# Two-layer gated transformer trunk with forgetting and sliding-window attention

A Trainium2 kernel in Tile, and a series of changes to it. Each change is traced through the code, then its result is given.

The kernel runs a forgetting-attention layer, a sliding-window layer and a final norm over 256 tokens, with activations and weights each split into a high and a low F32R part so that three products stand for one fp32 matmul. Weight pieces stream through "wraw" and "w" slots; `block` multiplies one piece for one half of a `Unit` into PSUM and calls `tick` as it goes. Attention work is queued with `after(steps, fn)` and issued between those matmuls, which are kept in program order on TensorE. Eight PSUM banks are shared by "acc" (two 2-bank slots), "S" (one 2-bank slot) and "T" (two 1-bank slots). Tile dependencies and slot releases order the engines and the DMAs.

## The inputs

The reference program's inputs, by name, type and shape:

~~~text
x: float32 [1, 256, 2048]
norm_g: float32 [2, 2048]
fox_w_in: float32 [1, 2048, 8224]
fox_b_f: float32 [1, 32]
fox_w_out: float32 [1, 2048, 2048]
swa_w_in: float32 [1, 2048, 4608]
swa_sinks: float32 [1, 32]
swa_w_out: float32 [1, 2048, 2048]
final_g: float32 [2048]
~~~

## The kernel

This version passes the check below.

~~~python
from contextlib import ExitStack
import numpy as np
import concourse.bass as bass
import concourse.tile as tile
from concourse import mybir
from concourse.masks import make_identity
from concourse._compat import with_exitstack
F32 = mybir.dt.float32
F32R = mybir.dt.float32r
AF = mybir.ActivationFunctionType
ALU = mybir.AluOpType
AX = mybir.AxisListType
P = 128
S = 256
D = 2048
KT = D // P
H = 32
HD = 64
KVH = 4
ROT = 16
EPS = 1e-6
HP = 200
WARM = 7
V_PARTS = (1, (1, 1), 1, 2, 2, 3, 3, 2)
QK_PARTS = (1, (1, 1), 1, 2, 2, 4, 4)
NORM0 = 74
FORGET = 8
FORGOT = 22
SINK = 8
BIAS = 14
SCALE_DUE = 8
FOX_DUE = ((21, 51), (51, 82), 111)
FOX_ODD = ((21, 51), (51, 82), 118)
FOX_FIRST = ((58, 94, 14, 32), (75, 109), 125)
FOX_NEXT = ((26, 54), (56, 86), 116)
SWA_DUE = ((35, 64), (52, 80), 90)
SECOND = 10
HALVES = 2
QBUFS = 1
KBUFS = 1
WBUFS = 5
LOOK = WBUFS - 2
NEG = -1e30
LOWEST = -3.4e38
SCALE = HD ** -0.5
@with_exitstack
def trunk(
    ctx: ExitStack,
    tc: tile.TileContext,
    xt_d: bass.AP,
    g_d: bass.AP,
    bf_d: bass.AP,
    vf_d: bass.AP,
    fox_in_d: bass.AP,
    fox_out_d: bass.AP,
    swa_in_d: bass.AP,
    swa_out_d: bass.AP,
    sink_d: bass.AP,
    rope_d: bass.AP,
    tail_g_d: bass.AP,
    out_d: bass.AP,
    tail_d: bass.AP,
):
    nc = tc.nc
    def mm(*args, **kw):
        tc.keep_in_program_order(nc.tensor.matmul(*args, **kw))
    def transpose(out, in_, ident):
        tc.keep_in_program_order(nc.tensor.transpose(out, in_, ident))
    cpool = ctx.enter_context(tc.tile_pool(name="const", bufs=1))
    g_sb = cpool.tile([P, 3, KT], F32, name="g_sb")
    nc.scalar.dma_start(out=g_sb, in_=g_d)
    big = ctx.enter_context(tc.tile_pool(name="big", bufs=1))
    wpool = ctx.enter_context(tc.tile_pool(name="weights", bufs=WBUFS))
    work = ctx.enter_context(tc.tile_pool(name="work", bufs=2))
    dram = ctx.enter_context(tc.tile_pool(name="dram", bufs=1, space=bass.MemoryType.DRAM))
    ps_acc = ctx.enter_context(tc.tile_pool(name="ps_acc", bufs=2, space=bass.MemoryType.PSUM))
    ps_s = ctx.enter_context(tc.tile_pool(name="ps_s", bufs=1, space=bass.MemoryType.PSUM))
    ps_t = ctx.enter_context(tc.tile_pool(name="ps_t", bufs=2, space=bass.MemoryType.PSUM))
    xs = big.tile([P, KT, 2, S], F32R, name="xs")
    ys = big.tile([P, KT, 2, S], F32R, name="ys")
    xT = big.tile([P, KT, S], F32, name="xT")
    clock = [0]
    due = {}
    def after(steps, fn):
        due.setdefault(clock[0] + max(steps, 1), []).append(fn)
    def tick():
        clock[0] += 1
        for fn in due.pop(clock[0], ()):
            with tc.high_priority(HP):
                fn()
    ones = cpool.tile([P, P], F32, name="ones")
    nc.vector.memset(ones, 1.0)
    warm = ps_s.tile([P, 2, 512], F32, tag="S", name="warm")[:, 0, :]
    for _ in range(WARM):
        mm(warm[:, 0:P], ones, ones, start=True, stop=True)
    def fill_where_not(ap, pattern, base, mult):
        return nc.gpsimd.affine_select(
            out=ap, in_=ap, compare_op=ALU.is_ge, fill=NEG, base=base,
            pattern=pattern, channel_multiplier=mult,
        )
    def inv_rms(sums, name, ps):
        for i, a in enumerate(sums):
            mm(ps[:, 0:S], ones, a, start=i == 0, stop=i == len(sums) - 1)
        v = cpool.tile([P, S], F32, tag="rms_v", name=f"v_{name}")
        nc.vector.tensor_scalar(v, ps[:, 0:S], 1.0 / D, EPS, op0=ALU.mult, op1=ALU.add)
        both = cpool.tile([P, S + 2], F32, tag="rms_r", name=f"r_{name}", bufs=2)
        r = both[:, 0:S]
        nc.scalar.activation(r, v, AF.Ln)
        nc.scalar.activation(r, r, AF.Exp, scale=-0.5)
        t = cpool.tile([P, S], F32, tag="rms_t", name=f"t_{name}")
        nc.vector.scalar_tensor_tensor(out=t, in0=r, scalar=-0.5, in1=r, op0=ALU.mult, op1=ALU.mult)
        nc.vector.tensor_mul(t, t, v)
        nc.vector.scalar_tensor_tensor(out=r, in0=t, scalar=1.5, in1=r, op0=ALU.add, op1=ALU.mult)
        for th in range(2):
            nc.vector.tensor_tensor_reduce(
                out=t[:, 0:P], in0=r[:, th * P : (th + 1) * P], in1=ident, scale=1.0, scalar=0.0,
                op0=ALU.mult, op1=ALU.add, accum_out=both[:, S + th : S + th + 1],
            )
        return both
    def split_x(kt, layer):
        g = g_sb[:, layer, kt : kt + 1]
        nc.scalar.activation(xs[:, kt, 0, :], xT[:, kt, :], AF.Copy, scale=g)
        nc.vector.scalar_tensor_tensor(
            out=xs[:, kt, 1, :], in0=xT[:, kt, :], scalar=g, in1=xs[:, kt, 0, :].bitcast(F32),
            op0=ALU.mult, op1=ALU.subtract,
        )
    class Unit:
        def __init__(self, pieces, kind, consume, n=256, acts=None, halves=True, stages=(), acc=None, apart=None):
            self.kind, self.consume, self.n, self.halves = kind, consume, n, halves
            self.stages, self.acc = stages, acc or (ps_acc, "acc")
            self.apart = apart
            self.acts = xs if acts is None else acts
            self.parts, kt = [], 0
            for src, sizes in pieces:
                off = 0
                for s in sizes:
                    self.parts.append((src, off, sum(sizes), kt, s))
                    off += s
                    kt += s
            assert kt == KT
            self.ps = [None, None]
    loaded = {}
    state = {}
    asked = set()
    def ask(unit, p, eng):
        src, off, total, _, _ = unit.parts[p]
        n = unit.n
        if off == 0 and (unit, p) not in asked:
            asked.add((unit, p))
            given = unit.stages[p] if p < len(unit.stages) else None
            if given is None:
                raw = wpool.tile([P, 1024], F32, tag="wraw", name="wraw", bufs=4)
            else:
                pool, tag, size, bufs = given
                raw = pool.tile([P, size], F32, tag=tag, name="wraw", bufs=bufs)
            raw = raw[:, 0 : total * n]
            if isinstance(src, tuple):
                raw = raw.rearrange("p (g k n) -> p g k n", g=2, k=total)
                for g in range(2):
                    eng.dma_start(out=raw[:, g], in_=src[g])
                raw = raw.rearrange("p g k n -> p k g n")
            else:
                raw = raw.rearrange("p (k n) -> p k n", n=n)
                eng.dma_start(out=raw, in_=src)
            unit.raw = raw
    def load(unit, p):
        src, off, _, _, s = unit.parts[p]
        n = unit.n
        ask(unit, p, nc.sync)
        raw = unit.raw[:, off : off + s, :]
        w = wpool.tile([P, 2048], F32R, tag="w", name="w")
        w = w[:, 0 : 2 * s * n].rearrange("p (k h n) -> p k h n", h=2, n=n)
        high, low = w[:, :, 0, :], w[:, :, 1, :]
        if isinstance(src, tuple):
            high, low = (a.rearrange("p k (g n) -> p k g n", g=2) for a in (high, low))
        state["split"] = nc.scalar.copy(high, raw)
        nc.vector.tensor_tensor(out=low, in0=raw, in1=high.bitcast(F32), op=ALU.subtract)
        loaded[unit, p] = w
    def block(unit, p, c):
        _, _, _, kt0, s = unit.parts[p]
        w, a = loaded[unit, p], unit.acts
        if p == 0 and (c == 0 or unit.apart):
            pool, tag, banks = unit.apart if c == 1 else (*unit.acc, 2)
            ps = pool.tile([P, banks, 512], F32, tag=tag, name="acc")
            if unit.apart:
                unit.ps[c] = ps[:, 0, :]
            else:
                unit.ps, unit.both = [ps[:, i, :] for i in range(2)], ps
        n = unit.n if unit.kind == "tok" else S
        both, ps = unit.ps[c], unit.ps[c][:, 0:n]
        cs = slice(c * P, (c + 1) * P)
        def operands(i):
            kt = kt0 + i
            if unit.kind == "tok":
                return a[:, kt, 0, cs], a[:, kt, 1, cs], w[:, i]
            return w[:, i, 0, cs], w[:, i, 1, cs], a[:, kt]
        first, last = kt0 == 0, kt0 + s == KT
        ops = [operands(i) for i in range(s)]
        def done():
            if p < len(unit.parts) - 1:
                return
            if unit.apart:
                unit.consume(c, both)
            elif c == 1 and unit.kind == "tok":
                for i in range(2):
                    unit.consume(i, unit.ps[i])
            elif c == 1:
                unit.consume(unit.both)
        def narrow():
            for i, (_, sl, mv) in enumerate(ops):
                mm(ps, sl, mv[:, 0, :], start=False, stop=last and i == s - 1)
                if i % 2:
                    tick()
            done()
        if unit.halves:
            for i, (sh, _, mv) in enumerate(ops):
                mm(both, sh, mv.rearrange("p h n -> p (h n)"), start=first and i == 0, stop=False)
                if i % 2:
                    tick()
            if s % 2:
                tick()
            return narrow
        if n == 512:
            for i, (sh, sl, mv) in enumerate(ops):
                mm(ps, sh, mv[:, 0, :], start=first and i == 0, stop=False)
                mm(ps, sh, mv[:, 1, :], start=False, stop=False)
                tick()
                mm(ps, sl, mv[:, 0, :], start=False, stop=last and i == s - 1)
                tick()
        else:
            for i, (sh, sl, mv) in enumerate(ops):
                mm(ps, sh, mv[:, 0, :], start=first and i == 0, stop=False)
                mm(ps, sl, mv[:, 0, :], start=False, stop=False)
            for i, (sh, _, mv) in enumerate(ops):
                mm(ps, sh, mv[:, 1, :], start=False, stop=last and i == s - 1)
                tick()
        done()
        return lambda: None
    def low_half(ps):
        s = work.tile([P, 2, S], F32, tag="half", name="half", bufs=HALVES)
        nc.scalar.copy(s, ps[:, :, S : 2 * S])
        return s
    def each(row):
        return row.unsqueeze(1).to_broadcast([P, 2, S])
    def quarters(src):
        return [(src[q // 2][:, q % 2 * 4 : q % 2 * 4 + 4, :], [4]) for q in range(4)]
    def whole(src, kind, consume, **kw):
        return Unit(quarters(src), kind, consume, **kw)
    def silu(z):
        e = work.tile([P, 2, S], F32, tag="gate_e", name="gate_e", bufs=1)[:, 0 : z.shape[1], :]
        nc.scalar.activation(e, z, AF.Abs)
        nc.scalar.activation(e, e, AF.Exp, scale=-1.0)
        nc.scalar.activation(e, e, AF.Ln, bias=1.0)
        nc.vector.scalar_tensor_tensor(
            out=e, in0=z, scalar=0.0, in1=e, op0=ALU.min, op1=ALU.subtract
        )
        nc.scalar.activation(e, e, AF.Exp)
        nc.vector.tensor_mul(z, z, e)
    def gate_consumer(get_r, group):
        def consume(ps):
            g = group.gt = work.tile([P, 2, S], F32, tag="gt", name="gt", bufs=3)
            nc.vector.tensor_add(g, ps[:, :, 0:S], low_half(ps))
            nc.vector.tensor_mul(g, g, each(get_r()[:, 0:S]))
            silu(g)
        return consume
    BLK = ((slice(0, P), 0), (slice(P, 3 * P), 1))
    def exps(st, nm):
        l = work.tile([P, 2, 2], F32, tag="l", name="l")
        for hh in range(2):
            for rng, qb in BLK:
                nc.scalar.activation(
                    st[:, hh, rng], st[:, hh, rng], AF.Exp,
                    bias=nm[:, qb, hh : hh + 1], accum_out=l[:, qb, hh : hh + 1],
                )
        return l
    def normalise(st, l):
        rl = work.tile([P, 2, 2], F32, tag="rl", name="rl")
        nc.vector.reciprocal(rl, l)
        for hh in range(2):
            for rng, qb in BLK:
                nc.vector.tensor_scalar_mul(st[:, hh, rng], st[:, hh, rng], rl[:, qb, hh : hh + 1])
    def fold(st, l):
        rl = work.tile([P, 2, 2], F32, tag="rl", name="rl")
        nc.vector.reciprocal(rl, l)
        first, second, third = (st[:, :, i * P : (i + 1) * P] for i in range(3))
        for hh in range(2):
            nc.scalar.mul(first[:, hh], first[:, hh], rl[:, 0, hh : hh + 1])
        nc.vector.tensor_add(second, second, third)
        for hh in range(2):
            nc.scalar.mul(second[:, hh], second[:, hh], rl[:, 1, hh : hh + 1])
    TOP, BOTTOM = slice(0, HD), slice(HD, P)
    def stack_q(t):
        q2 = work.tile([P, 2, 2, S], F32R, tag="q2", name="q2", bufs=QBUFS)
        for hh, (w, other) in enumerate(((TOP, BOTTOM), (BOTTOM, TOP))):
            nc.scalar.copy(q2[w, :, hh, :], t[w])
            nc.vector.tensor_sub(q2[other, :, hh, :], t[w], q2[w, :, hh, :].bitcast(F32))
        return [q2[:, j] for j in range(2)]
    class Pair:
        def __init__(self, j, operands, scale, soft, prepare):
            self.j, self.operands, self.scale, self.soft = j, operands, scale, soft
            self.prepare = prepare
        def early(self):
            self.bias = self.prepare()
        def product(self, out, hh, qb, keys):
            q2, kk = self.operands()
            mm(out, q2[:, hh, qb * P : (qb + 1) * P], kk[hh][:, :, 0:keys], start=True, stop=True)
        def reduce(self, high, hh, rng, qb):
            st = self.st[:, hh, rng]
            nc.vector.tensor_tensor_reduce(
                out=st, in0=high, in1=st, scale=self.scale, scalar=LOWEST,
                op0=ALU.add, op1=ALU.max, accum_out=self.mx[:, qb, hh : hh + 1],
            )
        def s(self):
            self.st = work.tile([P, 2, 3 * P], F32, tag="st", name="st")
            self.mx = work.tile([P, 2, 2], F32, tag="mx", name="mx")
            rng, qb = BLK[1]
            ps = ps_s.tile([P, 2, 512], F32, tag="S", name="ps_s")
            for hh in range(2):
                self.product(ps[:, hh], hh, qb, S)
            nc.vector.tensor_add(self.st[:, :, rng], ps[:, :, S:], self.bias[:, :, rng])
            for hh in range(2):
                self.reduce(ps[:, hh, 0:S], hh, rng, qb)
            after(self.second, self.s_first)
        def s_first(self):
            rng, qb = BLK[0]
            ps = ps_s.tile([P, 2, 512], F32, tag="S", name="ps_s")[:, 0, :]
            ps = ps.rearrange("p (h a k) -> p h a k", h=2, k=P)
            for hh in range(2):
                self.product(ps[:, hh], hh, qb, P)
            nc.vector.tensor_add(self.st[:, :, rng], ps[:, :, 1, :], self.bias[:, :, rng])
            for hh in range(2):
                self.reduce(ps[:, hh, 0, :], hh, rng, qb)
            self.soft(self.st, self.mx)
        def t(self, hh, group):
            pt = ps_t.tile([P, 512], F32, tag="T", name="pt")
            for b in range(3):
                transpose(pt[:, b * P : (b + 1) * P], self.st[:, hh, b * P : (b + 1) * P], ident)
            nc.scalar.copy(group.new_pts(self.j, hh)[:, hh, self.j, :], pt[:, 0 : 3 * P])
        def later(self, group, s, t, second=SECOND, bias=BIAS):
            self.second = second
            after(s - bias, self.early)
            after(s, self.s)
            after(t, lambda: self.t(0, group))
            after(t + 4, lambda: self.t(1, group))
    class JointPair(Pair):
        def s(self):
            self.st = work.tile([P, 2, 3 * P], F32, tag="st", name="st")
            self.mx = work.tile([P, 2, 2], F32, tag="mx", name="mx")
            ps = ps_s.tile([P, 2, 512], F32, tag="S", name="ps_s2")
            first = ps[:, :, S:].rearrange("p h (a k) -> p h a k", k=P)
            q2, kk = self.operands()
            for hh in range(2):
                self.product(first[:, hh], hh, 0, P)
            for hh in range(2):
                for part in range(2):
                    mm(
                        ps[:, hh, 0:S], q2[:, hh, P : 2 * P], kk[hh][:, part, :],
                        start=part == 0, stop=part == 1,
                    )
            (rng0, _), (rng1, _) = BLK
            nc.vector.tensor_add(self.st[:, :, rng0], first[:, :, 1, :], self.bias[:, :, rng0])
            for hh in range(2):
                self.reduce(first[:, hh, 0, :], hh, rng0, 0)
            for hh in range(2):
                nc.vector.tensor_tensor_reduce(
                    out=self.st[:, hh, rng1], in0=ps[:, hh, 0:S], in1=self.bias[:, hh, rng1],
                    scale=self.scale, scalar=LOWEST, op0=ALU.add, op1=ALU.max,
                    accum_out=self.mx[:, 1, hh : hh + 1],
                )
            self.soft(self.st, self.mx)
        def later(self, group, s, t):
            after(s, self.s)
            after(t, lambda: self.both_t(group))
        def both_t(self, group):
            pt = ps_t.tile([P, 512], F32, tag="T", name="pt_w")
            pt = pt.rearrange("p (h b k) -> p h b k", h=2, b=2)
            for hh in range(2):
                for b in range(2):
                    transpose(pt[:, hh, b, :], self.st[:, hh, b * P : (b + 1) * P], ident)
            pts = group.new_pts(self.j, 0)[:, :, self.j, :]
            nc.scalar.copy(pts[:, :, 0:P], pt[:, :, 0, :])
            nc.vector.tensor_mul(
                pts[:, :, P:].rearrange("p h (b k) -> p h b k", b=2),
                pt[:, :, 1, :].unsqueeze(2).to_broadcast([P, 2, 2, P]),
                apart.unsqueeze(1).to_broadcast([P, 2, 2, P]),
            )
    class Group:
        pts_home = work, "pts"
        def new_pts(self, j, hh):
            if j == hh == 0:
                pool, tag = self.pts_home
                self.pts = pool.tile([P, 2, 2, 3 * P], F32, tag=tag, name="pts", bufs=1)
            return self.pts
        def attend(self, kt, due, together, same):
            self.kt = kt
            for j, steps in enumerate(due[0:2]):
                self.pair(j).later(self, *steps)
            if together:
                after(due[2], lambda: self.values(together, same))
        def values(self, together, same):
            psys = []
            for G in together:
                psy = ps_t.tile([P, 512], F32, tag="T", name="psy")
                psys.append(psy)
                for js in [slice(0, 2)] if same else [slice(j, j + 1) for j in range(2)]:
                    for hh in range(2):
                        o = psy[hh * HD : (hh + 1) * HD, :].rearrange("p (j n) -> p j n", j=2)[:, js, :]
                        p = G.pts[:, hh, js, :]
                        v = [G.v_of(js.start, b, hh) for b in range(2)]
                        mm(o, v[0], p[:, :, 0:S], start=True, stop=False)
                        mm(o[:, :, P:S], v[1], p[:, :, S : 3 * P], start=False, stop=True)
            for G, psy in zip(together, psys):
                y = G.gt
                out = ys[:, G.kt : G.kt + 2]
                nc.vector.tensor_mul(y, psy.rearrange("p (j n) -> p j n", j=2), y)
                nc.scalar.copy(out[:, :, 0, :], y)
                nc.vector.tensor_sub(out[:, :, 1, :], y, out[:, :, 0, :].bitcast(F32))
    fox_scope = tc.tile_pool(name="fox", bufs=2)
    fox = fox_scope.__enter__()
    r0 = lambda: state["r0"]
    negc_d = dram.tile([H, 3 * P], F32, name="negc_d")
    cq = fox.tile([P, 2, H], F32, name="cq", bufs=1)
    once = fox.tile([P, 2, 3 * P], F32, tag="bc", name="once").rearrange("p a b -> p (a b)")
    ones_row, z, a = (once[0:H, i * S : (i + 1) * S] for i in range(3))
    nc.gpsimd.memset(ones_row, 1.0)
    def forget(zt):
        pt = ps_t.tile([P, 512], F32, tag="T", name="pt_z")
        for th in range(2):
            transpose(pt[0:H, th * P : (th + 1) * P], zt[:, th, :], ident)
        nc.vector.tensor_scalar_add(z, pt[0:H, 0:S], bf_sb)
        nc.scalar.activation(a, z, AF.Abs)
        nc.scalar.activation(a, a, AF.Exp, scale=-1.0)
        nc.scalar.activation(a, a, AF.Ln, bias=1.0)
        nc.vector.scalar_tensor_tensor(out=z, in0=z, scalar=0.0, in1=a, op0=ALU.min, op1=ALU.subtract)
        c = fox.tile([H, S], F32, name="c", bufs=1)
        nc.vector.tensor_tensor_scan(c, ones_row, z, 0.0, op0=ALU.mult, op1=ALU.add)
        nc.vector.tensor_scalar_mul(a, c, -1.0)
        nc.gpsimd.dma_start(out=negc_d[:, 0:P], in_=a[:, 0:P])
        nc.gpsimd.dma_start(out=negc_d[:, P : 3 * P], in_=a)
        def back():
            pt = ps_t.tile([P, 512], F32, tag="T", name="pt_c")
            for th in range(2):
                transpose(pt[:, th * H : (th + 1) * H], c[:, th * P : (th + 1) * P], ident[0:H, 0:H])
            state["forgot"] = True
            nc.vector.tensor_copy(cq, pt[:, 0 : 2 * H].rearrange("p (t h) -> p t h", t=2))
        after(FORGOT, back)
    def scaled(out, ps, scale):
        nc.scalar.activation(out, ps[:, 0:256], AF.Copy, scale=scale)
        nc.vector.scalar_tensor_tensor(
            out=out, in0=ps[:, 256:512], scalar=scale, in1=out, op0=ALU.mult, op1=ALU.add
        )
    class FoxGroup(Group):
        def __init__(self, g):
            self.g = g
        def q(self, ps):
            t = fox.tile([P, 2, S], F32, tag="q", name="q", bufs=1)
            nc.vector.tensor_add(t, ps[:, :, 0:S], low_half(ps))
            nc.vector.tensor_mul(t, t, each(state["r08"][:, 0:S]))
            self.qT = stack_q(t)
        def k(self, ps):
            t = fox.tile([P, 2, S], F32, tag="k", name="k", bufs=1)
            nc.vector.tensor_add(t, ps[:, :, 0:S], low_half(ps))
            nc.vector.tensor_mul(t, t, each(r0()[:, 0:S]))
            kk = self.kT = fox.tile([P, 2, 2, 2, S], F32R, tag="kk", name="kk", bufs=KBUFS)
            for hh, (w, other) in enumerate(((TOP, BOTTOM), (BOTTOM, TOP))):
                nc.scalar.copy(kk[w, :, hh, 0, :], t[w])
                nc.scalar.copy(kk[other, :, hh, 0, :], t[w])
                high = kk[w, :, hh, 0, :].bitcast(F32)
                nc.vector.tensor_sub(kk[w, :, hh, 1, :], t[w], high)
                nc.vector.tensor_sub(kk[other, :, hh, 1, :], t[w], high)
            due = (FOX_FIRST, FOX_NEXT, FOX_DUE, FOX_ODD)[min(self.g, 2 + self.g % 2)] if self.g < 7 else FOX_DUE
            alone = self.g in (0, 7)
            if self.g % 2 and not alone:
                self.pts_home = fox, "pts_odd"
            mates = (self,) if alone else () if self.g % 2 else (groups[self.g - 1], self)
            self.attend(2 * self.g, due, mates, False)
        def v_pair(self, other):
            def consume(c, ps):
                if c == 0:
                    self.vt = fox.tile([P, 2, 512], F32, tag="vg", name="vg", bufs=1)
                    self.vg, other.vg = [None, None], [None, None]
                nc.scalar.mul(self.vt[:, c, :], ps, r0()[:, S + c : S + c + 1])
                self.vg[c], other.vg[c] = (self.vt[:, c, i * 256 : (i + 1) * 256] for i in range(2))
            return consume
        def v(self, c, ps):
            if c == 0:
                self.vt = fox.tile([P, 2, 512], F32, tag="vg", name="vg", bufs=1)
                self.vg = [None, None]
            vg = self.vg[c] = self.vt[:, c, 0:256]
            if self.g > 0:
                scaled(vg, ps, r0()[:, S + c : S + c + 1])
                return
            r = r0()[:, S + c : S + c + 1]
            nc.scalar.mul(self.vt[:, c, 0 : 256 + H], ps[:, 0 : 256 + H], r)
            if c == 1:
                zt = self.vt[:, :, 256 : 256 + H]
                after(FORGET, lambda: forget(zt))
        def pair(self, j):
            h0 = 4 * self.g + 2 * j
            def bias():
                assert "forgot" in state
                bc = fox.tile([P, 2, 3 * P], F32, tag="bc", name="bc")
                nc.gpsimd.dma_start(out=bc, in_=negc_d[h0 : h0 + 2, :].partition_broadcast(P))
                for hh in range(2):
                    diagonal = bc[:, hh, :].rearrange("p (b k) -> p b k", k=P)[:, 0:3:2, :]
                    filled = fill_where_not(diagonal, [[0, 2], [-1, P]], 0, 1)
                if h0 == SINK:
                    with tc.issue_after(filled.ins):
                        nc.gpsimd.dma_start(out=state["sink"], in_=sink_d.partition_broadcast(P))
                return bc
            def soft(st, mx):
                c2 = cq[:, :, h0 : h0 + 2]
                nc.vector.tensor_add(mx, mx, c2)
                nc.vector.tensor_sub(mx, c2, mx)
                normalise(st, exps(st, mx))
            def operands():
                return self.qT[j], (self.kT[:, j, 0], self.kT[:, j, 1])
            return Pair(j, operands, 1.0, soft, bias)
        def v_of(self, j, b, hh):
            return self.vg[b][:, (2 * j + hh) * HD : (2 * j + hh + 1) * HD]
    def cut(source, sizes):
        sizes = [list(n) if isinstance(n, tuple) else [n] for n in sizes]
        ends = np.cumsum([sum(n) for n in sizes]).tolist()
        return [(source(b - sum(n), b), n) for b, n in zip(ends, sizes)]
    units = []
    groups = [FoxGroup(g) for g in range(8)]
    for g, G in enumerate(groups):
        if g == 0:
            half, gt, st = (work, "half", 2 * S, HALVES), (work, "gt", 2 * S, 3), (work, "st", 6 * P, 2)
            uv = Unit(
                cut(lambda a, b: vf_d[:, a:b], V_PARTS), "tok", G.v, n=256 + H, halves=False, apart=(ps_t, "T", 1),
                stages=(
                    (work, "q2", 4 * S, QBUFS), (work, "pts", 12 * P, 1), None, st, st, (fox, "bc", 6 * P, 2),
                ),
            )
            uq, uk = (
                Unit(
                    cut(lambda a, b, w=fox_in_d[i, 0]: w[a // 8][:, a % 8 : a % 8 + b - a], QK_PARTS),
                    "wgt", consume, stages=(half, (fox, own, 2 * S, 1), None, gt) + more, acc=acc,
                )
                for i, own, consume, more, acc in (
                    (0, "q", G.q, (gt,), None), (1, "k", G.k, ((fox, "vg", 4 * S, 1),), (ps_s, "S")),
                )
            )
            units += [uv, uq, uk, whole(fox_in_d[3, g], "wgt", gate_consumer(r0, G))]
            continue
        uq = whole(fox_in_d[0, g], "wgt", G.q)
        uk = whole(fox_in_d[1, g], "wgt", G.k)
        ug = whole(fox_in_d[3, g], "wgt", gate_consumer(r0, G))
        G.units = [uq, uk, ug]
        if g == 7:
            units += [uq, uk, ug, whole(fox_in_d[2, g], "tok", G.v)]
        elif g % 2:
            pieces = [
                (tuple(fox_in_d[2, i, q // 4, :, q % 4 * 2 : q % 4 * 2 + 2, :] for i in (g, g + 1)), [2])
                for q in range(8)
            ]
            units += [uq, uk, Unit(pieces, "tok", G.v_pair(groups[g + 1]), n=512, halves=False), ug]
        else:
            units += [uq, uk, ug]
    def out_units(src, done):
        def consumer(u):
            def consume(ps):
                x = xT[:, 2 * u : 2 * u + 2, :]
                nc.vector.tensor_add(x, low_half(ps), x)
                nc.vector.tensor_add(x, ps[:, :, 0:S], x)
                for c in range(2):
                    done(2 * u + c)
            return consume
        first = [
            whole(src[u], "wgt", consumer(u), acts=ys, acc=(ps_s, "S") if u == 2 else None)
            for u in range(3)
        ]
        return first + [whole(src[u], "wgt", consumer(u), acts=ys) for u in range(3, 8)]
    def square_into(sums, m):
        s = work.tile([P, 2, S], F32, tag="half", name="sq", bufs=HALVES)[:, 0, :]
        nc.scalar.activation(s, xT[:, m, :], AF.Square)
        if m == 0:
            acc = cpool.tile([P, S], F32, tag="ssq", name="acc", bufs=2)
            sums.append(acc)
            nc.gpsimd.tensor_copy(acc, s)
        else:
            nc.gpsimd.tensor_add(sums[0], sums[0], s)
    sums1, sums2 = [], []
    swa = None
    def to_layer1(m):
        split_x(m, 1)
        square_into(sums1, m)
        if m == KT - 1:
            def norm():
                nonlocal swa
                fox_scope.__exit__(None, None, None)
                swa = ctx.enter_context(tc.tile_pool(name="swa", bufs=2))
                state["r1"] = r = inv_rms(
                    sums1, "n1", ps_s.tile([P, 2, 512], F32, tag="S", name="ps_n1")[:, 0, :]
                )
                rope = swa.tile([P, 2, S], F32, name="rope_c", bufs=1)
                nc.sync.dma_start(out=rope, in_=rope_d)
                nc.vector.tensor_mul(rope, rope, r[:, 0:S].unsqueeze(1).to_broadcast([P, 2, S]))
                state["rr"] = rope
                after(20, tail_residual)
            after(19, norm)
    FM = KT - 2
    tail = {}
    def tail_residual():
        pt = ps_t.tile([P, 512], F32, tag="T", name="pt_r")
        for th in range(2):
            for j in range(2):
                o = (2 * th + j) * P
                transpose(pt[:, o : o + P], xT[:, FM + j, th * P : (th + 1) * P], ident)
        tail["x"] = swa.tile([P, 2, 2 * P], F32, name="tail_x", bufs=1)
        nc.scalar.copy(tail["x"], pt.rearrange("p (t f) -> p t f", t=2))
    def to_end(m):
        square_into(sums2, m)
        nc.scalar.mul(xT[:, m, :], xT[:, m, :], g_sb[:, 2, m : m + 1])
        if m == FM - 1:
            tail["g"] = work.tile([P, 2, S], F32, tag="gate_e", name="tail_g", bufs=1)[:, 0, :]
            nc.sync.dma_start(out=tail["g"], in_=tail_g_d.partition_broadcast(P))
            def columns():
                ps = ps_s.tile([P, 2, 512], F32, tag="S", name="ps_cols")[:, 0, :]
                for th in range(2):
                    mm(
                        ps[:, th : th + 1], sums2[0][:, th * P : (th + 1) * P], ones[:, 0:1],
                        start=True, stop=True,
                    )
                tail["ss"] = work.tile([P, 2], F32, tag="mx", name="tail_ss")
                nc.vector.tensor_scalar(
                    tail["ss"], ps[:, 0:2], 1.0 / D, EPS, op0=ALU.mult, op1=ALU.add
                )
            after(16, columns)
    def finish(th, ps):
        t = slice(th * P, (th + 1) * P)
        x = tail["x"][:, th, :]
        nc.vector.tensor_add(x, ps[:, 0 : 2 * P], x)
        rest = work.tile([P, 2, 3 * P], F32, tag="st", name="rest").rearrange("p a b -> p (a b)")
        xg, sq = rest[:, 0:S], rest[:, S : 2 * S]
        ss, v, r, w = (work.tile([P, 1], F32, tag=f"tail{i}", name=f"tail{i}") for i in range(4))
        nc.vector.tensor_tensor_reduce(
            out=sq, in0=x, in1=x, scale=1.0, scalar=0.0, op0=ALU.mult, op1=ALU.add, accum_out=ss
        )
        nc.vector.tensor_scalar(
            v, ss, 1.0 / D, tail["ss"][:, th : th + 1], op0=ALU.mult, op1=ALU.add
        )
        nc.scalar.activation(r, ss, AF.Ln, scale=1.0 / D, bias=tail["ss"][:, th : th + 1])
        nc.scalar.activation(r, r, AF.Exp, scale=-0.5)
        nc.vector.scalar_tensor_tensor(out=w, in0=r, scalar=-0.5, in1=r, op0=ALU.mult, op1=ALU.mult)
        nc.vector.tensor_scalar(w, w, v, 1.5, op0=ALU.mult, op1=ALU.add)
        nc.vector.tensor_mul(r, r, w)
        nc.vector.tensor_mul(xg, x, tail["g"])
        def scale():
            rows = ps_s.tile([P, 2, 512], F32, tag="S", name="rows")[:, 0, :]
            mm(rows[:, 0:P], r.to_broadcast([P, P]), ident, start=True, stop=True)
            nc.scalar.mul(xg, xg, r)
            nc.scalar.dma_start(out=tail_d[th], in_=xg)
            scaled = wpool.tile([P, 2048], F32, tag="w", name="scaled")
            scaled = scaled[:, 0 : FM * P].rearrange("p (m t) -> p m t", t=P)
            m0 = 0
            for i, n in enumerate((2, 4, 4, 4)):
                m1 = m0 + n
                nc.vector.tensor_mul(
                    scaled[:, m0:m1, :], xT[:, m0:m1, t],
                    rows[:, 0:P].unsqueeze(1).to_broadcast([P, n, P]),
                )
                eng = (nc.sync, nc.scalar)[i % 2]
                eng.dma_start(out=out_d[th, :, m0:m1, :], in_=scaled[:, m0:m1, :])
                m0 = m1
        if th == 0:
            after(SCALE_DUE, scale)
        else:
            scale()
    fox_units = units
    first_out = out_units(fox_out_d, to_layer1)
    r1 = lambda: state["r1"]
    hr = ROT // 2
    PARTNER = [i ^ hr if i < ROT else i for i in range(32)]
    def rotate(ps):
        rr = state["rr"]
        t = swa.tile([P, 2, S], F32, tag="rot_t", name="rot_t", bufs=1)
        nc.vector.tensor_add(t, ps[:, :, 0:S], low_half(ps))
        u = swa.tile([P, 2, S], F32, tag="rot", name="rot", bufs=1)
        nc.vector.stream_shuffle(
            u.rearrange("p c s -> p (c s)"), t.rearrange("p c s -> p (c s)"), PARTNER
        )
        nc.vector.tensor_mul(t, t, each(rr[:, 0, :]))
        nc.vector.tensor_mul(u, u, each(rr[:, 1, :]))
        return t, u
    def swa_k(ps):
        kk = state["kk"] = swa.tile([P, KVH, 2, S], F32R, name="kk", bufs=1)
        t, u = rotate(ps)
        for c in range(2):
            ks = work.tile([P, 2, S], F32, tag="gt", name="ks", bufs=3)
            nc.vector.tensor_add(ks[TOP, 0, :], t[TOP, c], u[TOP, c])
            nc.vector.tensor_add(ks[BOTTOM, 1, :], t[BOTTOM, c], u[BOTTOM, c])
            nc.scalar.copy(ks[BOTTOM, 0, :], ks[TOP, 0, :])
            nc.scalar.copy(ks[TOP, 1, :], ks[BOTTOM, 1, :])
            out = kk[:, 2 * c : 2 * c + 2]
            nc.scalar.copy(out[:, :, 0, :], ks)
            nc.vector.tensor_sub(out[:, :, 1, :], ks, out[:, :, 0, :].bitcast(F32))
    def swa_v(c, ps):
        if c == 0:
            state["vs"] = swa.tile([P, 2, 256], F32, name="vs", bufs=1)
        scaled(state["vs"][:, c, :], ps, r1()[:, S + c : S + c + 1])
    class SwaGroup(Group):
        def __init__(self, u):
            self.u = u
        def q(self, ps):
            if self.u % 2:
                self.pts_home = swa, "pts_odd"
            t, u = rotate(ps)
            nc.vector.tensor_add(t, t, u)
            self.qT = stack_q(t)
            self.attend(2 * self.u, SWA_DUE, (self.other, self) if self.u % 2 else (), True)
        def pair(self, j):
            h0 = 4 * self.u + 2 * j
            kv = self.u // 2
            def soft(st, mx):
                sk = sink[:, h0 : h0 + 2].unsqueeze(1).to_broadcast([P, 2, 2])
                nc.vector.tensor_tensor(out=mx, in0=mx, in1=sk, op=ALU.max)
                nc.vector.tensor_scalar_mul(mx, mx, -1.0)
                es = work.tile([P, 2, 2], F32, tag="es", name="es")
                nc.vector.tensor_add(es, mx, sk)
                nc.scalar.activation(es, es, AF.Exp)
                l = exps(st, mx)
                nc.vector.tensor_add(l, l, es)
                fold(st, l)
            def operands():
                kk = state["kk"][:, kv]
                return self.qT[j], (kk, kk)
            pair = JointPair(j, operands, SCALE, soft, None)
            pair.bias = smask.unsqueeze(1).to_broadcast([P, 2, 3 * P])
            return pair
        def v_of(self, j, b, hh):
            kv = self.u // 2
            return state["vs"][:, b, kv * HD : (kv + 1) * HD]
    swa_units = [whole(swa_in_d[8], "wgt", swa_k), whole(swa_in_d[9], "tok", swa_v)]
    swa_groups = [SwaGroup(u) for u in range(8)]
    for u, G in enumerate(swa_groups):
        G.other = swa_groups[u - u % 2]
        swa_units.append(whole(swa_in_d[u], "wgt", G.q))
        swa_units.append(whole(swa_in_d[10 + u], "wgt", gate_consumer(r1, G)))
    last_out = out_units(swa_out_d, to_end)
    last_out[7] = whole(
        swa_out_d[7], "tok", finish, acts=ys, halves=False, apart=(ps_acc, "acc", 2)
    )
    XP = [(0, 1), (1, 3), (3, 4), (4, 6), (6, 8), (8, 12), (12, 16)]
    PLAN = (
        "x0 s0 w3 x1 s1 w6 s2 w9 x2 s3 w12 x3 s4 s5 w15 x4 s6 s7 w18 q0 q1 q2 x5 s8 s9 s10 s11 w19 q3 x6"
        " w20 q4 q5 s12 s13 w21 q6 w22 l14 l15 w23 q7 w24 w25"
    )
    def load_x(q):
        a, b = XP[q]
        eng = nc.scalar if q == 1 else nc.sync
        eng.dma_start(out=xT[:, a:b, :], in_=xt_d[:, a:b, :])
    ssq0 = work.tile([P, 2, S], F32, tag="gate_e", name="ssq0", bufs=1)
    def square_x(j):
        x2 = xT[:, 2 * j : 2 * j + 2, :]
        if j == 0:
            nc.scalar.activation(ssq0, x2, AF.Square)
            return
        sq = work.tile([P, 2, S], F32, tag="gt", name="sq", bufs=3)
        nc.scalar.activation(sq, x2, AF.Square)
        nc.vector.tensor_add(ssq0, ssq0, sq)
        if j == 7:
            nc.vector.tensor_add(ssq0[:, 0, :], ssq0[:, 0, :], ssq0[:, 1, :])
    def norm0():
        state["r0"] = r = inv_rms(
            [ssq0[:, 0, :]], "n0", ps_t.tile([P, 512], F32, tag="T", name="ps_n0")
        )
        r08 = cpool.tile([P, S], F32, name="r08")
        nc.vector.tensor_scalar_mul(r08, r[:, 0:S], SCALE)
        state["r08"] = r08
    def in_turn(units):
        return [(u, p) for u in units for p in range(len(u.parts))]
    def out_stream(units):
        early = [(u, p) for u in units[0:3] for p in range(3)] + [(u, 3) for u in units[0:3]]
        return early + in_turn(units[3:])
    v0, q0, k0 = fox_units[0:3]
    start = [(u, p) for p in range(4) for u in (v0, q0, k0)]
    start += [(q0, 4), (k0, 4), (v0, 4), (q0, 5), (k0, 5), (v0, 5)]
    start += [(q0, 6), (v0, 6), (v0, 7), (k0, 6), (q0, 7), (v0, 8), (k0, 7)]
    stream = (
        start + in_turn(fox_units[3:]) + out_stream(first_out) + in_turn(swa_units) + out_stream(last_out)
    )
    fetched = [0]
    def fetch(upto):
        while fetched[0] < min(upto, len(stream)):
            load(*stream[fetched[0]])
            fetched[0] += 1
    nc.scalar.preload_act_table_set("natural_log_exp_and_others")
    after(NORM0, norm0)
    for what, n in ((step[0], int(step[1:])) for step in PLAN.split()):
        if what == "x":
            load_x(n)
        elif what == "s":
            split_x(n, 0)
        elif what == "l":
            with tc.issue_after(state["split"].ins):
                split_x(n, 0)
        elif what == "q":
            with tc.issue_after(state["split"].ins):
                square_x(n)
        else:
            fetch(n)
    bf_sb = cpool.tile([H, 1], F32, name="bf_sb")
    nc.gpsimd.dma_start(out=bf_sb, in_=bf_d)
    ident = cpool.tile([P, P], F32, name="ident")
    make_identity(nc, ident)
    smask = cpool.tile([P, 3 * P], F32, name="smask")
    nc.gpsimd.memset(smask, 0.0)
    fill_where_not(smask[:, 0:P], [[-1, P]], 0, 1)
    fill_where_not(smask[:, P : 2 * P], [[1, P]], -1, -1)
    fill_where_not(smask[:, 2 * P : 3 * P], [[-1, P]], 0, 1)
    apart = cpool.tile([P, 2, P], F32, name="apart")
    nc.gpsimd.memset(apart, 1.0)
    for b, (base, pattern, mult) in enumerate(((-1, -1, 1), (0, 1, -1))):
        nc.gpsimd.affine_select(
            out=apart[:, b, :], in_=apart[:, b, :], compare_op=ALU.is_ge, fill=0.0, base=base,
            pattern=[[pattern, P]], channel_multiplier=mult,
        )
    sink = cpool.tile([P, H], F32, name="sink")
    state["sink"] = sink
    paired = fox_units[fox_units.index(groups[2].units[0]):] + first_out[3:] + last_out[3:7]
    paired += swa_units
    paired = {u for u in paired if u.halves}
    prev, held = None, []
    for i, (u, p) in enumerate(stream):
        if u in paired:
            if p % 2 == 0:
                if prev is not None:
                    block(*prev, 1)()
                    prev = None
                fetch(i + WBUFS)
            held += [block(u, p, c) for c in range(2)]
            if p % 2:
                for k, narrow in enumerate(held):
                    narrow()
                    if k == 1:
                        fetch(i + WBUFS)
                held = []
            continue
        fetch(i + 1 + LOOK)
        if u is last_out[7]:
            if p == 0 and prev is not None:
                block(*prev, 1)()
            block(u, p, 0)()
            continue
        block(u, p, 0)()
        if prev is not None:
            block(*prev, 1)()
        prev = (u, p)
    for p in range(len(last_out[7].parts)):
        block(last_out[7], p, 1)()
def _units(w, n, per):
    k, cols = w.shape
    w = w.reshape(k // P // per, per, P, cols // n, n)
    return np.ascontiguousarray(w.transpose(3, 0, 2, 1, 4))
def _rope():
    half = ROT // 2
    inv = (np.float32(500000.0) ** (-np.arange(half, dtype=np.float32) / np.float32(half))).astype(np.float32)
    ang = inv[:, None] * np.arange(S, dtype=np.float32)[None, :]
    cos, sin = np.cos(ang), np.sin(ang)
    t = np.zeros((2, 2, HD, S), np.float32)
    t[0] = 1.0
    t[0, :, :half], t[0, :, half:ROT] = cos, cos
    t[1, :, :half], t[1, :, half:ROT] = -sin, sin
    return np.ascontiguousarray(t.reshape(2, P, S).transpose(1, 0, 2))
def _layout(x, norm_g, fox_w_in, fox_b_f, fox_w_out, swa_w_in, swa_sinks, swa_w_out, final_g):
    c = np.ascontiguousarray
    x, norm_g, final_g = np.asarray(x), np.asarray(norm_g), np.asarray(final_g)
    win, wout = np.asarray(fox_w_in)[0], np.asarray(fox_w_out)[0]
    sin, sout = np.asarray(swa_w_in)[0], np.asarray(swa_w_out)[0]
    xt = x[0].T.reshape(KT, P, S).transpose(1, 0, 2)
    g = np.concatenate([norm_g, final_g[None]], 0).reshape(3, KT, P).transpose(2, 0, 1)
    fox = _units(win[:, : 4 * D], 256, 8)
    vf = np.concatenate([win[:, 2 * D : 2 * D + 256], win[:, 4 * D :]], 1).reshape(KT, P, 256 + H)
    return {
        "xt": c(xt),
        "g": c(g),
        "bf": c(np.asarray(fox_b_f).reshape(H, 1)),
        "vf": c(vf.transpose(1, 0, 2)),
        "fox_in": fox.reshape(4, 8, *fox.shape[1:]),
        "fox_out": _units(wout, 256, 8),
        "swa_in": _units(sin, 256, 8),
        "swa_out": _units(sout, 256, 8),
        "sink": c(np.asarray(swa_sinks)[0]),
        "rope": _rope(),
        "tail_g": c(final_g[-2 * P :]),
    }
def kernel(**inputs):
    import concourse.bacc as _bacc
    import concourse.tile as _tile
    from concourse import mybir as _mybir
    from concourse.bass_utils import run_bass_kernel_spmd as _run
    nc = _bacc.Bacc("TRN2", target_bir_lowering=False, num_devices=1)
    arrays, args = {}, []
    for name, a in _layout(**inputs).items():
        arrays[f"in_{name}_dram"] = a
        args.append(nc.dram_tensor(f"in_{name}_dram", a.shape, _mybir.dt.from_np(a.dtype), kind="ExternalInput").ap())
    for i, shape in enumerate(((2, P, KT - 2, P), (2, P, 2 * P))):
        args.append(nc.dram_tensor(f"out_{i}_dram", shape, F32, kind="ExternalOutput").ap())
    with _tile.TileContext(nc) as tc:
        trunk(tc, *args)
    r = _run(nc, [arrays], core_ids=[0])
    a, b = (np.asarray(r.results[0][f"out_{i}_dram"]) for i in range(2))
    a = a.transpose(0, 3, 2, 1).reshape(S, D - 2 * P)
    return np.concatenate([a, b.reshape(S, 2 * P)], 1)[None]
~~~

## The check

Each version is built for the chip and then run in the instruction-level simulator with its race detector on. The run must end, and the outputs must be finite and agree with the reference within bounds. A version can fail by a data race (a PSUM bank conflict among them), a semaphore race, a deadlock, NaN or inf, wrong values, a read of memory that it has not written, or a refusal by the build. The simulator fills memory that was never written with NaN and refuses most reads of bytes that still belong to an earlier tile. Tile gives a tile its slot at its first write; tiles of one tag take their slots in the order in which the code first writes them, while other ready work may be reordered; a deadlock over slots is found when the kernel is built.

## Change 1, to the kernel above

This one passes the check and is taken as given; a later change starts from it.

~~~diff
--- before.py
+++ after.py
@@ -410,11 +410,12 @@
                         mm(o, v[0], p[:, :, 0:S], start=True, stop=False)
                         mm(o[:, :, P:S], v[1], p[:, :, S : 3 * P], start=False, stop=True)
             for G, psy in zip(together, psys):
-                y = G.gt
-                out = ys[:, G.kt : G.kt + 2]
-                nc.vector.tensor_mul(y, psy.rearrange("p (j n) -> p j n", j=2), y)
-                nc.scalar.copy(out[:, :, 0, :], y)
-                nc.vector.tensor_sub(out[:, :, 1, :], y, out[:, :, 0, :].bitcast(F32))
+                nc.vector.tensor_mul(G.gt, psy.rearrange("p (j n) -> p j n", j=2), G.gt)
+                self.spread(G)
+        def spread(self, G):
+            y, out = G.gt, ys[:, G.kt : G.kt + 2]
+            nc.scalar.copy(out[:, :, 0, :], y)
+            nc.vector.tensor_sub(out[:, :, 1, :], y, out[:, :, 0, :].bitcast(F32))
     fox_scope = tc.tile_pool(name="fox", bufs=2)
     fox = fox_scope.__enter__()
     r0 = lambda: state["r0"]
~~~

## Change 2, on top of change 1

~~~diff
--- before.py
+++ after.py
@@ -279,15 +279,12 @@
         for hh in range(2):
             for rng, qb in BLK:
                 nc.vector.tensor_scalar_mul(st[:, hh, rng], st[:, hh, rng], rl[:, qb, hh : hh + 1])
-    def fold(st, l):
+    def normalise_rows(st, l):
         rl = work.tile([P, 2, 2], F32, tag="rl", name="rl")
         nc.vector.reciprocal(rl, l)
-        first, second, third = (st[:, :, i * P : (i + 1) * P] for i in range(3))
         for hh in range(2):
-            nc.scalar.mul(first[:, hh], first[:, hh], rl[:, 0, hh : hh + 1])
-        nc.vector.tensor_add(second, second, third)
-        for hh in range(2):
-            nc.scalar.mul(second[:, hh], second[:, hh], rl[:, 1, hh : hh + 1])
+            for rng, qb in BLK:
+                nc.scalar.mul(st[:, hh, rng], st[:, hh, rng], rl[:, qb, hh : hh + 1])
     TOP, BOTTOM = slice(0, HD), slice(HD, P)
     def stack_q(t):
         q2 = work.tile([P, 2, 2, S], F32R, tag="q2", name="q2", bufs=QBUFS)
@@ -372,17 +369,9 @@
             after(s, self.s)
             after(t, lambda: self.both_t(group))
         def both_t(self, group):
-            pt = ps_t.tile([P, 512], F32, tag="T", name="pt_w")
-            pt = pt.rearrange("p (h b k) -> p h b k", h=2, b=2)
-            for hh in range(2):
-                for b in range(2):
-                    transpose(pt[:, hh, b, :], self.st[:, hh, b * P : (b + 1) * P], ident)
-            pts = group.new_pts(self.j, 0)[:, :, self.j, :]
-            nc.scalar.copy(pts[:, :, 0:P], pt[:, :, 0, :])
-            nc.vector.tensor_mul(
-                pts[:, :, P:].rearrange("p h (b k) -> p h b k", b=2),
-                pt[:, :, 1, :].unsqueeze(2).to_broadcast([P, 2, 2, P]),
-                apart.unsqueeze(1).to_broadcast([P, 2, 2, P]),
+            turned = group.new_pts(self.j, 0)[:, group.u % 2 * 2 + self.j]
+            nc.vector.transpose(
+                turned.rearrange("p h k -> p (h k)"), self.st.rearrange("p h k -> p (h k)")
             )
     class Group:
         pts_home = work, "pts"
@@ -701,12 +690,17 @@
         if c == 0:
             state["vs"] = swa.tile([P, 2, 256], F32, name="vs", bufs=1)
         scaled(state["vs"][:, c, :], ps, r1()[:, S + c : S + c + 1])
+        if c == 1:
+            nc.gpsimd.dma_start(out=vs_d.rearrange("(c p) n -> p c n", c=2), in_=state["vs"])
+            vr = state["vr"] = swa.tile([P, 2 * NB, 256], F32, name="vr", bufs=1)
+            for a in range(NB):
+                nc.gpsimd.dma_start(out=vr[a * B : (a + 1) * B], in_=vs_d.rearrange("(k i) n -> i k n", i=B))
+    B, NB = 32, P // 32
+    vs_d = dram.tile([S, 256], F32, name="vs_d")
     class SwaGroup(Group):
         def __init__(self, u):
             self.u = u
         def q(self, ps):
-            if self.u % 2:
-                self.pts_home = swa, "pts_odd"
             t, u = rotate(ps)
             nc.vector.tensor_add(t, t, u)
             self.qT = stack_q(t)
@@ -723,16 +717,51 @@
                 nc.scalar.activation(es, es, AF.Exp)
                 l = exps(st, mx)
                 nc.vector.tensor_add(l, l, es)
-                fold(st, l)
+                normalise_rows(st, l)
             def operands():
                 kk = state["kk"][:, kv]
                 return self.qT[j], (kk, kk)
             pair = JointPair(j, operands, SCALE, soft, None)
             pair.bias = smask.unsqueeze(1).to_broadcast([P, 2, 3 * P])
             return pair
-        def v_of(self, j, b, hh):
+        def new_pts(self, j, hh):
+            if j == self.u % 2 == 0:
+                self.pts = swa.tile([P, 4, 2, 3 * P], F32, tag="turned", name="turned", bufs=1)
+            return self.other.pts
+        def values(self, together, same):
             kv = self.u // 2
-            return state["vs"][:, b, kv * HD : (kv + 1) * HD]
+            turned, vr = self.other.pts, state["vr"]
+            pair = ps_s.tile([P, 2, 512], F32, tag="S", name="psy_s")
+            banks = [pair[:, 0], pair[:, 1]] + [ps_t.tile([P, 512], F32, tag="T", name="psy") for _ in range(2)]
+            wanted = [
+                [[(0, k) for k in range(a + 1)], [(1, k) for k in range(a, NB + a + 1)]] for a in range(NB)
+            ]
+            wanted = [
+                [(qb, k, k == ks[0][1], k == ks[-1][1]) for ks in two for qb, k in ks] for two in wanted
+            ]
+            for i in range(max(map(len, wanted))):
+                for a in range(NB):
+                    if i >= len(wanted[a]):
+                        continue
+                    qb, k, first, last = wanted[a][i]
+                    rows = slice(a * B, (a + 1) * B)
+                    for hh in range(2):
+                        out = banks[a][hh * HD : (hh + 1) * HD, 0 : 2 * S]
+                        out = out[:, 0 : 8 * B].rearrange("p (n b i) -> p n b i", n=4, b=2)[:, :, qb, :]
+                        o = qb * P + k * B
+                        mm(
+                            out, vr[rows, k, kv * HD : (kv + 1) * HD], turned[rows, :, hh, o : o + B],
+                            start=first, stop=last, skip_group_check=True, tile_position=(a * B, hh * HD),
+                        )
+            for g, G in enumerate(together):
+                y = G.gt.rearrange("p j (b a i) -> p a (j b) i", b=2, a=NB)
+                mine = slice(g * 4 * B, (g + 1) * 4 * B)
+                both = pair[:, :, mine].rearrange("p a (m i) -> p a m i", i=B)
+                nc.vector.tensor_mul(y[:, 0:2], both, y[:, 0:2])
+                for a in range(2, NB):
+                    one = banks[a][:, mine].rearrange("p (m i) -> p m i", i=B)
+                    nc.vector.tensor_mul(y[:, a], one, y[:, a])
+                self.spread(G)
     swa_units = [whole(swa_in_d[8], "wgt", swa_k), whole(swa_in_d[9], "tok", swa_v)]
     swa_groups = [SwaGroup(u) for u in range(8)]
     for u, G in enumerate(swa_groups):
@@ -811,13 +840,6 @@
     fill_where_not(smask[:, 0:P], [[-1, P]], 0, 1)
     fill_where_not(smask[:, P : 2 * P], [[1, P]], -1, -1)
     fill_where_not(smask[:, 2 * P : 3 * P], [[-1, P]], 0, 1)
-    apart = cpool.tile([P, 2, P], F32, name="apart")
-    nc.gpsimd.memset(apart, 1.0)
-    for b, (base, pattern, mult) in enumerate(((-1, -1, 1), (0, 1, -1))):
-        nc.gpsimd.affine_select(
-            out=apart[:, b, :], in_=apart[:, b, :], compare_op=ALU.is_ge, fill=0.0, base=base,
-            pattern=[[pattern, P]], channel_multiplier=mult,
-        )
     sink = cpool.tile([P, H], F32, name="sink")
     state["sink"] = sink
     paired = fox_units[fox_units.index(groups[2].units[0]):] + first_out[3:] + last_out[3:7]
~~~

SWA attention now turns probabilities with VectorE 32×32 transposes and forms values from row-tiled matmuls over four PSUM banks, with `vs` reloaded through DRAM as `vr`. Two things are to be checked: whether `turned` and `vr` fit in SBUF beside the other pools, and whether each `psy_s` can take the one "S" slot without waiting on `last_out[2]`, which needs its result.

`rope_c`, `tail_x`, `rot_t`, `rot` and `vs` take 2 KiB each per partition and `kk` takes 8, which makes 18 KiB. "pts_odd" is gone, but `turned` adds 4 × 2 × 384 × 4 bytes = 12 KiB and `vr` adds 8 × 256 × 4 bytes = 8 KiB, so `swa` needs 38 KiB. Still open beside it are `big` with 80, `weights` with 40 + 16, `work` with 28 and `const` with over 9.5. The Trainium skill's "SBUF — State Buffer" gives about 208 KiB usable, so less than 34.5 KiB remains. The pool does not fit.

The "S" slot holds a second fault. After `q` of group 7 come 32 gate steps and eleven 4-step blocks, so `last_out[2]` takes "S" at step 76, while `values` asks for `psy_s` at step 90. That accumulator is released after part 3, which reads `ys` columns 12 to 15, and `spread` writes those only after `psy_s`. Slots are scheduled when `TileContext` is left; the pool's space is settled earlier, inside `trunk`.

Verdict: the build refuses it.

Result: the version was refused by the build.

~~~text
ValueError: Not enough space for pool "swa" with 38 kb per partition, max_allocated=0 in MemoryType.SB. There was 33.4375 kb per partition left
  Pool allocated at kernel.py:583
  line 925, in kernel: trunk(tc, *args)
~~~

## Change 3, to the kernel above

~~~diff
--- before.py
+++ after.py
@@ -704,8 +704,6 @@
         def __init__(self, u):
             self.u = u
         def q(self, ps):
-            if self.u % 2:
-                self.pts_home = swa, "pts_odd"
             t, u = rotate(ps)
             nc.vector.tensor_add(t, t, u)
             self.qT = stack_q(t)
~~~

Odd SWA groups no longer set `pts_home` to the `swa` pool, so even and odd groups both take `pts` from `work` under tag "pts" with `bufs=1`. Two things are to be checked: whether the even group's `pts` can be released before the odd group's first write in `both_t`, and whether `values` reads each mate's own probabilities.

An even SWA group passes an empty `together` to `attend`, so its `pts` is read only by its odd mate's `values`, 90 steps after the odd `q`. The odd group's two `both_t` calls come at steps 64 and 80. Its `new_pts` now asks for a second tile of tag "pts", which has one slot, held by the even tile. The odd write `nc.scalar.copy(pts[:, :, 0:P], pt[:, :, 0, :])` must therefore wait for matmuls issued later in `values`.

Those matmuls write `psy`, a tile of tag "T" with two slots. The odd `pt_w` for `j` 0 holds one and the odd `pt_w` for `j` 1 holds the other, and the transposes precede `values` in TensorE's program order. Both `pt_w` tiles are freed only by reads that write the odd `pts`. So odd `pts` waits for even `pts`, even `pts` for `psy`, `psy` for a `pt_w`, and both `pt_w` for odd `pts`.

As for the mates, `G.pts` names each group's own tile, so `values` would read the right probabilities. The circle of slots is closed before that.

Verdict: it deadlocks.

Result: the version deadlocked.

~~~text
DeadlockException: Deadlock detected!
Tile pts_5749 (needed by I-5750, InstTensorCopy from kernel.py::381) is waiting for a slot of tag 'pts' (without tag= or offset=, a tile's tag is its name) of pool 'work' (bufs=1); all of that tag's slots are held by pts_5474.
Tile w_5863 (needed by I-5864, InstTensorCopy from kernel.py::176) is waiting for a slot of tag 'w' (without tag= or offset=, a tile's tag is its name) of pool 'weights' (bufs=5); all of that tag's slots are held by w_5672, w_5733, w_5768, w_5798, w_5818.
Tile psy_5841 (needed by I-5842, InstMatmult from kernel.py::66) is waiting for a slot of tag 'T' of pool 'ps_t' (bufs=2); all of that tag's slots are held by pt_w_5744, pt_w_5809.
[cut]
~~~

## Change 4, to the kernel above

~~~diff
--- before.py
+++ after.py
@@ -212,7 +212,7 @@
                 if i % 2:
                     tick()
             done()
-        if unit.halves:
+        if unit.halves or (unit.apart and unit.kind == "tok" and unit.n == 256 and c == 0):
             for i, (sh, _, mv) in enumerate(ops):
                 mm(both, sh, mv.rearrange("p h n -> p (h n)"), start=first and i == 0, stop=False)
                 if i % 2:
@@ -228,11 +228,13 @@
                 mm(ps, sl, mv[:, 0, :], start=False, stop=last and i == s - 1)
                 tick()
         else:
+            seeds = bool(unit.apart) and n == 256
+            kw = {"skip_group_check": True} if seeds else {}
             for i, (sh, sl, mv) in enumerate(ops):
-                mm(ps, sh, mv[:, 0, :], start=first and i == 0, stop=False)
-                mm(ps, sl, mv[:, 0, :], start=False, stop=False)
+                mm(ps, sh, mv[:, 0, :], start=first and i == 0, stop=False, **kw)
+                mm(ps, sl, mv[:, 0, :], start=False, stop=False, **kw)
             for i, (sh, _, mv) in enumerate(ops):
-                mm(ps, sh, mv[:, 1, :], start=False, stop=last and i == s - 1)
+                mm(ps, sh, mv[:, 1, :], start=False, stop=(last or seeds) and i == s - 1, **kw)
                 tick()
         done()
         return lambda: None
@@ -598,7 +600,7 @@
                 nc.sync.dma_start(out=rope, in_=rope_d)
                 nc.vector.tensor_mul(rope, rope, r[:, 0:S].unsqueeze(1).to_broadcast([P, 2, S]))
                 state["rr"] = rope
-                after(20, tail_residual)
+                after(150, tail_residual)
             after(19, norm)
     FM = KT - 2
     tail = {}
@@ -630,14 +632,21 @@
             after(16, columns)
     def finish(th, ps):
         t = slice(th * P, (th + 1) * P)
-        x = tail["x"][:, th, :]
-        nc.vector.tensor_add(x, ps[:, 0 : 2 * P], x)
+        if th == 0:
+            x = tail["x"][:, th, :]
+            nc.vector.tensor_add(x, ps[:, 0:S], x)
+            nc.vector.tensor_add(x, ps[:, S : 2 * S], x)
+        else:
+            x = ps[:, 0:S]
         rest = work.tile([P, 2, 3 * P], F32, tag="st", name="rest").rearrange("p a b -> p (a b)")
         xg, sq = rest[:, 0:S], rest[:, S : 2 * S]
         ss, v, r, w = (work.tile([P, 1], F32, tag=f"tail{i}", name=f"tail{i}") for i in range(4))
-        nc.vector.tensor_tensor_reduce(
-            out=sq, in0=x, in1=x, scale=1.0, scalar=0.0, op0=ALU.mult, op1=ALU.add, accum_out=ss
-        )
+        if th == 0:
+            nc.vector.tensor_tensor_reduce(
+                out=sq, in0=x, in1=x, scale=1.0, scalar=0.0, op0=ALU.mult, op1=ALU.add, accum_out=ss
+            )
+        else:
+            nc.scalar.activation(sq, x, AF.Square, accum_out=ss)
         nc.vector.tensor_scalar(
             v, ss, 1.0 / D, tail["ss"][:, th : th + 1], op0=ALU.mult, op1=ALU.add
         )
@@ -651,7 +660,7 @@
             rows = ps_s.tile([P, 2, 512], F32, tag="S", name="rows")[:, 0, :]
             mm(rows[:, 0:P], r.to_broadcast([P, P]), ident, start=True, stop=True)
             nc.scalar.mul(xg, xg, r)
-            nc.scalar.dma_start(out=tail_d[th], in_=xg)
+            (nc.sync, nc.scalar)[th].dma_start(out=tail_d[th], in_=xg)
             scaled = wpool.tile([P, 2048], F32, tag="w", name="scaled")
             scaled = scaled[:, 0 : FM * P].rearrange("p (m t) -> p m t", t=P)
             m0 = 0
@@ -661,7 +670,7 @@
                     scaled[:, m0:m1, :], xT[:, m0:m1, t],
                     rows[:, 0:P].unsqueeze(1).to_broadcast([P, n, P]),
                 )
-                eng = (nc.sync, nc.scalar)[i % 2]
+                eng = (nc.sync, nc.scalar)[i % 2 * th]
                 eng.dma_start(out=out_d[th, :, m0:m1, :], in_=scaled[:, m0:m1, :])
                 m0 = m1
         if th == 0:
@@ -843,12 +852,16 @@
             if p == 0 and prev is not None:
                 block(*prev, 1)()
             block(u, p, 0)()
+            if p == 1:
+                block(u, 0, 1)()
+                seeded = u.ps[1][:, 0:S]
+                nc.vector.tensor_add(seeded, seeded, tail["x"][:, 1, :])
             continue
         block(u, p, 0)()
         if prev is not None:
             block(*prev, 1)()
         prev = (u, p)
-    for p in range(len(last_out[7].parts)):
+    for p in range(1, len(last_out[7].parts)):
         block(last_out[7], p, 1)()
 def _units(w, n, per):
     k, cols = w.shape
~~~

In `last_out[7]`, the first token half uses wide matmuls, the second is seeded in PSUM with its residual after part 0, `finish` follows suit, `tail_residual` runs later, and output queues change. Two things are to be checked: whether parts 1 onward accumulate onto the seeded bank after part 0's `stop`, and whether `tail["x"]` is written before the seed and counted once per half.

Only `c == 0` takes the wide path, so the second half keeps the narrow branch. Part 0 starts with `start=True`, covers 256 columns and 128 partitions, and ends with `stop` because `seeds` holds. The Trainium skill's "PSUM — Partial Sum Buffer" states that neither a stop nor a VectorE write changes the written bits. The seed thus changes data alone, and parts 1 to 3, with `start=False` and `skip_group_check=True`, add onto it. Bank tracking places them after the add.

`norm` runs 19 steps into the 576 SWA steps and `tail_residual` 150 later, well ahead of the seed. It reads `xT` columns 14 and 15, which `consumer` 0 to 6 never update. For `th == 0`, `finish` adds both PSUM halves to `tail["x"]` once; for `th == 1` it reads the seeded sum alone.

`columns` is due after 16 steps, and 20 precede `finish(0, ps)`. The first `scale` is due after 8, and 12 remain.

Verdict: it passes the check.

Result: the version passed the check.
